# A change to a kernel

A Trainium2 kernel in raw Bass. Each change is traced through the code before it is run; then its result is given, and at the end why.

## The inputs

From the reference program:

~~~python
D_MODEL = 1024
BATCH = 1
SEQ = 256
DEPTH = 1
GRID_W = 64
CTX_LEN = 256
EPS = 1e-6
ROPE_THETA = 10000.0
Q_BLOCK = 128
DIFF_HEADS = 4
DIFF_HEAD_DIM = 64
DIFF_V_DIM = 2 * DIFF_HEAD_DIM
DIFF_WIDTH = DIFF_HEADS * DIFF_V_DIM
DIFF_SCALE = DIFF_HEAD_DIM ** -0.5
MLA_HEADS = 4
MLA_NOPE = 128
MLA_ROPE = 64
MLA_V = 128
MLA_Q_RANK = 256
MLA_KV_RANK = 128
MLA_WIDTH = MLA_HEADS * MLA_V
MLA_SCALE = (MLA_NOPE + MLA_ROPE) ** -0.5
MIX_WIDTH = DIFF_WIDTH + MLA_WIDTH
ROPE_PAIRS = DIFF_HEAD_DIM // 4
IN_SPLITS = (DIFF_HEADS * 2 * DIFF_HEAD_DIM,
             DIFF_HEADS * 2 * DIFF_HEAD_DIM,
             DIFF_HEADS * DIFF_V_DIM,
             MLA_Q_RANK,
             MLA_KV_RANK,
             MLA_ROPE)
IN_COLS = sum(IN_SPLITS)
N_EXPERTS = 32
TOP_K = 4
D_FF = 1024
SWIGLU_LIMIT = 7.0
SWIGLU_ALPHA = 1.702
MOE_BLOCK = 128
POOL_WINDOWS = (2, 4, 8, 16)
POOL_GROUP = D_MODEL // 8
POOL_WIDTH = len(POOL_WINDOWS) * POOL_GROUP
DIL_HEADS_PER_GROUP = 4
S5_CH = 16
def setup_inputs(seed=0):
    out = dict(first_inputs(seed))
    for name, value in second_inputs(seed + 1).items():
        if name != "x":
            out[name + "_2"] = value
    return out
def setup_inputs(seed=0):
    import zlib
    import numpy as np
    out = dict(_drawn_inputs(seed))
    spreads = {}
    factors = {'attn_norm_w': 3.099,
     'q_norm_w': 8.0,
     'kv_norm_w': 8.0,
     'lambda_q1': 3.338,
     'lambda_q2': 200.0,
     'lambda_k2': 3.135,
     'subln_w': 3.532,
     'router_b': 10.663,
     'b1': 8.0,
     'b2': 8.0,
     'attn_norm_g_2': 4.152,
     'pool_scale_2': 6.681,
     's5_a_re_2': 64.0,
     's5_a_im_2': 31.4,
     's5_log_dt_2': 33.096,
     's5_b_re_2': 43.752,
     's5_b_im_2': 44.896,
     's5_c_re_2': 44.16,
     's5_c_im_2': 43.416,
     'ffn_norm_g_2': 13.331,
     'final_norm_g_2': 22.829,
     'rel_bias_2': 3.505}
    for name, (base, spread) in spreads.items():
        noise = np.random.default_rng([zlib.crc32(name.encode()), seed]).standard_normal(out[name].shape)
        drawn = base * np.exp(spread * noise) if base else spread * noise
        out[name] = jnp.asarray(drawn.astype(out[name].dtype))
    for name, factor in factors.items():
        out[name] = (out[name] * factor).astype(out[name].dtype)
    return out
~~~

## The kernel

This version passes the check below. Parts that the changes do not touch are left out, as marked.

~~~python
from contextlib import ExitStack
import concourse.bass as bass
from concourse import mybir
ALU = mybir.AluOpType
ACT = mybir.ActivationFunctionType
F32 = mybir.dt.float32
AX_X = mybir.AxisListType.X
EPS = 1e-6
NS = 8
NX = 7
N1 = 4
SLOT = 2048
WHOLE = [(0, 1), (2, 3), (4, 5), (6, 7), (NS + 6, NS + 5), (NS + 4, NS + 3), (NS + 2, NS + 1), (NS + NX, NS + NX + 1), (NS + NX + 2, NS + NX + 3)]
NE = 32
S = 128
# ... lines 16 to 19 left out
    at = 0
# ... lines 21 to 33 left out
        one = Waits(self.eng)
        one.seen = dict(self.seen)
        return one
    def wait_ge(self, sem, value):
        if value > self.seen.get(id(sem), 0):
            self.eng.wait_ge(sem, value)
            self.seen[id(sem)] = value
# ... lines 41 to 43 left out
    def count(self, ins):
        ins.then_inc(self.sem, 1)
        self.n += 1
        return self.n
    def wait(self):
        self.waits.wait_ge(self.sem, self.n)
class Group:
    def __init__(self, bank, n, room, use):
        self.bank, self.n, self.room, self.use = bank, n, room, use
class Load:
    def __init__(self, slot, fill, after, src, m, n, rank=None, added=0, part=None):
        self.added, self.part, self.slots = added, part, None
        self.slot, self.fill, self.after, self.src, self.m, self.n, self.rank = slot, fill, after, src, m, n, rank
# ... lines 57 to 63 left out
        self.banks, self.at = list(banks), -1
# ... lines 65 to 67 left out
    def group(self, key, bank=None, moved=True, parts=1):
        bank = self.next_bank() if bank is None else bank
        self.n += parts
        room = self.uses[bank]
        self.uses[bank] += 1 if moved else 0
        self.groups[key] = Group(bank, self.n, room, self.uses[bank])
        return bank
# ... lines 75 to 87 left out
    def weight(self, key, src, n, per=4, homes=None):
# ... lines 89 to 95 left out
        first = slots[0]
        self.fills[first] = self.fills.get(first, 0) + 1
        after = max(self.spent_at.get(i, 0) for i in slots)
# ... lines 99 to 111 left out
        for one in self.weights[key][1]:
# ... lines 113 to 117 left out
        old = self.homes[k:] + self.homes[:k]
        self.homes, self.turn, self.held = old[:len(old) - fresh] + self.held + old[len(old) - fresh:], 0, []
    def spent(self, key):
        for one in self.weights[key][1]:
            self.spent_at[one.slot] = self.n
def build(nc, I, out):
    ctx = ExitStack()
    with ctx:
# ... lines 126 to 136 left out
        AR = 30280
        TOP = AR - 2048
        arena = sb("arena", AR)
        PS = ctx.enter_context(nc.psum_tensor("PS", [128, 4096], F32))
# ... lines 141 to 149 left out
        at = [0, 0]
# ... lines 151 to 179 left out
        ident = C("ident")
        xv = xT[:, :].rearrange("p (k t) -> p k t", k=8)
        pe_done = sem("pe_done")
        moved = [sem(f"bank_moved{i}") for i in range(8)]
# ... lines 184 to 198 left out
        plan = Plan(range(NS))
        plan.rotate(range(8))
        G, T, RMS = plan.groups, plan.ticks, {}
        def psum(key, a=0, b=512):
            g = G[key].bank * 512
            return PS[:, g + a:g + b]
        def rms_plan(key, K, n, bank=None):
# ... lines 206 to 294 left out
        sums = {}
# ... lines 296 to 325 left out
        ROPE_FROM = {"dq": (128, 0, 256), "dk": (128, 256, 512), "kr": (64, 256, 512), "qr": (64, 0, 256)}
        ROTS_PRE = {"score": [0, 1, 2, 3], "turn": [4], "value": [5], "mcol": [6]}
        pre_turns = {k: -1 for k in ROTS_PRE}
        ROPES, PBUF = [s[1:] for s in PRE if s[0] == "rope"], []
# ... lines 330 to 412 left out
        TURNS = [s for s in PRE if s[0] == "turn"]
# ... lines 414 to 439 left out
            def room(g):
                w.wait_ge(moved[g.bank], g.room)
# ... lines 442 to 1030 left out
        at[0] = KEPT_TOP
# ... lines 1032 to 1062 left out
        plan.homes = [(4, 5), (6, 7)] + [(NS + i, NS + i - 1) for i in (6, 4, 2)] + [(NS, NS + NX + N1)]
        plan.held = [(0, 1), (2, 3)]
        plan.turn = 0
# ... lines 1066 to 1120 left out
        def plan_experts(x, p, steps):
            p.rotate(range(4, 8))
            for s in steps:
# ... lines 1124 to 1151 left out
                elif kind == "down":
                    for k in range(0, 8, 2):
                        if k % 4 == 0 and not (fixed and k == 0):
                            at = slice(k * 128, k * 128 + 512)
# ... lines 1156 to 1193 left out
        more = Plan([])
        more.homes = WHOLE[:7] + [(NS, NS + NX + N1)]
# ... lines 1196 to 1198 left out
        MORE.pe_done, MORE.moved, MORE.slot_in = sem("pe_done_more"), [sem(f"bank_moved_more{i}") for i in range(8)], {i: sem(f"slot_in_more{i}") for i in sorted({one.slot for one in more.loads})}
        EXPERTS.pe_done, EXPERTS.moved, EXPERTS.slot_in = pe_done, moved, slot_in
        def tensor_route(pe, w):
            def room(g):
                w.wait_ge(moved[g.bank], g.room)
# ... lines 1204 to 1218 left out
        def tensor_experts(pe, w, x, steps):
# ... lines 1220 to 1223 left out
            def room(g):
                w.wait_ge(x.moved[g.bank], g.room)
# ... lines 1226 to 1231 left out
            for s in steps:
                kind = s[0]
                if kind == "gather":
# ... lines 1235 to 1239 left out
                    for c in range(2):
                        room(g_of["gx", i, c])
                        for j in range(4):
                            for t in range(2):
                                f = (2 * c + j // 2) * 256
                                of = hm[t][:, f:f + 256].rearrange("t (p a) -> t a p", a=2)
                                m = pe.matmul(bank(("gx", i, c), j * S, (j + 1) * S), of[:, j % 2, :], sel[:, t, :], start=t == 0, stop=t == 1, skip_group_check=True)
                        m.then_inc(x.pe_done, 1)
                elif kind == "gates":
                    i = s[1]
                    r0, lanes, first, width = x.units[i]
# ... lines 1251 to 1257 left out
                elif kind == "up":
                    _, i, k = s
                    r0, lanes, first, width = x.units[i]
                    rows = [slice(n * width, (n + 1) * width) for n in range(lanes)]
# ... lines 1262 to 1281 left out
                elif kind == "down":
                    i = s[1]
                    r0, lanes, first, width = x.units[i]
                    rows = [slice(n * width, (n + 1) * width) for n in range(lanes)]
# ... lines 1286 to 1307 left out
                elif kind == "flip":
                    i = s[1]
                    for c in range(2):
                        w.wait_ge(x.acted, 2 * i + c + 1)
                        room(g_of["flip", i, c])
                        for j in range(4):
                            of = um[c].rearrange("t (p a) -> t a p", a=4)
# ... lines 1315 to 1370 left out
        def scalar_experts(act, w, own, x, steps):
# ... lines 1372 to 1375 left out
            for s in steps:
# ... lines 1377 to 1414 left out
                elif kind == "b2":
                    for c in range(4):
                        g = g_of["b2", c]
                        w.wait_ge(pe_done, g.n)
                        act.activation(yacc[:, 2 * c:2 * c + 2, :], bank(("b2", c)).rearrange("p (a b) -> p a b", a=2), ACT.Copy).then_inc(moved[g.bank], 1)
# ... lines 1420 to 1483 left out
        def vector_experts(dve, w, own, x, steps):
# ... lines 1485 to 1488 left out
            for s in steps:
                kind = s[0]
                if kind == "pick":
                    i = s[1]
                    r0, lanes, first, width = x.units[i]
# ... lines 1494 to 1497 left out
                    for t in range(2):
                        io = iota1[:, first:first + width].unsqueeze(1).to_broadcast([128, lanes, width])
                        of = at_of[:, t, r0:r0 + lanes].unsqueeze(2).to_broadcast([128, lanes, width])
# ... lines 1501 to 1505 left out
                elif kind == "gates":
                    i = s[1]
                    r0, lanes, first, width = x.units[i]
# ... lines 1509 to 1516 left out
                    for n in range(lanes):
                        rows = slice(n * width, (n + 1) * width)
# ... lines 1519 to 1579 left out
                    own.count(dve.scalar_tensor_tensor(out=krow[0:32, :], in0=bank(("count",), 0, 32)[0:32, :], scalar=32.0, in1=keyrow[0:32, :], op0=ALU.mult, op1=ALU.add))
                    own.count(dve.tensor_scalar(kcol[0:32, :], bank(("count",), 32, 33)[0:32, :], 32.0, keycol[0:32, :], ALU.mult, ALU.add))
                    dve.tensor_copy(ccol[0:32, :], bank(("count",), 32, 33)[0:32, :]).then_inc(moved[g.bank], 1)
# ... lines 1583 to 1623 left out
        def load_all(sp, w, loads, done, filled):
            known = {}
            for one in loads:
# ... lines 1627 to 1639 left out
                rows = src.rearrange("e (p j) n -> p e (j n)", p=128)[:, :, a:a + one.m * SLOT]
                sp.dma_start(slot_view(one.slot, one.m).unsqueeze(1), rows).then_inc(filled[one.slot], 16)
# ... lines 1642 to 1651 left out
        by_use = sorted(range(NS), key=lambda i: plan.spent_at[i])
        plan.slots, gate_slots, plan.turn = by_use[0:6], by_use[6:], 0
        at[0] = 0
# ... lines 1655 to 1661 stand in the diff
        ysT, ysb, ydl, ypl = take(4, 256), take(4, 256), take(2, 256), take(4, 256)
        Ct, St = take(4, 256), take(4, 256)
        bt, cc = take(2, 512), take(2, 512)
# ... lines 1665 to 1670 stand in the diff
        gst = [slot_view(i).rearrange("p (k t) -> p k t", k=8) for i in gate_slots]
        ct = scr[:, 0:1024].rearrange("p (a b) -> p a b", a=2)
        ctmp = scr[:, 1024:1536]
        hr, xr, xi, tm = [scr[:, i * 512:(i + 1) * 512].rearrange("p (a b) -> p a b", a=2) for i in range(4)]
        g1 = scr[:, 0:1024].rearrange("p (a b) -> p a b", a=4)
        sgl = [scr[:, 1024:1280], scr[:, 1280:1536]]
        dmx, dden = [sm() for _ in range(8)], [sm() for _ in range(8)]
        at[0] = 0
# ... lines 1679 to 1688 left out
        s5_in, tab_in, T_in = sem("s5_factors_in"), sem("tab_in"), [sem(f"T_in{i}") for i in range(2)]
        stick_z, stick_s, stick_e, stick_w = sem("stick_z"), sem("stick_s"), sem("stick_e"), sem("stick_w")
        dil_max, dil_exp, dil_p = sem("dil_max"), sem("dil_exp"), sem("dil_p")
# ... lines 1692 to 1696 left out
        x2_square, ff_root, out_square = sem("x2_square"), sem("ff_root"), sem("out_square")
# ... lines 1698 to 1703 stand in the diff
        def projV_steps(name, c0, n):
            for j in range(0, n, 512):
                for t in range(2):
                    yield [("projV", name, c0, n, j, t)]
        def gate_steps(bi):
            for f in range(8):
                yield [("gate", bi, f)]
        def filler_steps():
            yield from projT_steps("lq", 512, 6)
            yield from projT_steps("lk", 1280, 6)
            yield from projV_steps("lv", 2048, 768)
            yield from projT_steps("pu", 0, 4)
            first = [("poolmix",)]
            for one in gate_steps(2):
                yield first + one
                first = []
            yield from gate_steps(1)
            first = [("poolprod",)]
            for f in range(8):
                yield first + [("branch", 0, f)]
                first = []
        def attention_steps():
            for a in (0, 2):
# ... lines 1727 to 1740 stand in the diff
            for q in range(4):
                for hp in range(2):
                    yield left + [("s5body", q, hp)]
                    left = [("s5out", q, hp)]
                left.append(("s5y", q))
            yield left + [("gelu",)]
# ... lines 1747 to 1751 left out
        for one in projT_steps("sq", 2816, 4):
            POST += one
        put(rec)
        for one in projT_steps("sk", 3328, 4):
# ... lines 1756 to 1758 left out
        for n, one in enumerate(projV_steps("sv", 3840, 512)):
# ... lines 1760 to 1762 left out
        for n, one in enumerate(filler_steps()):
# ... lines 1764 to 1769 left out
        for one in att:
            POST += one
        POST += [("kept", 0, j) for j in range(0, 8, 2)]
        POST += [("glu", f) for f in range(4)]
        POST += [("kept", 1, j) for j in range(0, 8, 2)]
        POST += [("branch", 3, f) for f in range(8)]
        POST += [("x2", 0)]
        for f in range(1, 8):
# ... lines 1778 to 1784 stand in the diff
            turn_of[name] += 1
            return ROTS[name][turn_of[name] % len(ROTS[name])]
# ... lines 1787 to 1793 left out
        for s in POST:
# ... lines 1795 to 1806 left out
            elif kind == "projT":
                _, name, c0, tiles, j = s
# ... lines 1809 to 1815 left out
            elif kind == "projV":
                _, name, c0, n, j, t = s
# ... lines 1818 to 1853 left out
            elif kind == "poolprod":
                plan.weight("pool_w", I["pool_w"], 128)
                for i in range(0, 4, 2):
                    both = from_rot("b")
                    plan.group(("poolp", i), both)
                    plan.group(("poolp", i + 1), both)
                    G["poolp", i + 1].room = G["poolp", i].room
# ... lines 1861 to 1876 stand in the diff
                    s5_bank = from_rot("o")
                for j in range(2):
                    plan.group(s + (j,), from_rot("b"))
# ... lines 1880 to 1902 left out
        plan.slots = oldest[0:2] + gate_slots + oldest[2:]
        plan.turn = 0
# ... lines 1905 to 1931 left out
        plan.group(("outfactor",))
# ... lines 1933 to 1948 stand in the diff
            return 2 * q + hp + 1
        def tensor_post(pe, w):
            def tile(key, k, a, b):
                per, mine = plan.weights[key]
                one = mine[k // per]
# ... lines 1954 to 1956 left out
            def room(g):
                w.wait_ge(moved[g.bank], g.room)
# ... lines 1959 to 1977 left out
            for s in POST:
# ... lines 1979 to 2004 left out
                elif kind == "projT":
                    _, name, c0, tiles, j = s
# ... lines 2007 to 2013 left out
                elif kind == "projV":
                    _, name, c0, n, j, t = s
# ... lines 2016 to 2042 left out
                elif kind == "kept":
                    _, i_, f = s
# ... lines 2045 to 2052 stand in the diff
                            one = G["stick", h, 2]
                            w.wait_ge(moved[one.bank], one.use)
                    room(G[s])
                    for q in range(2):
                        a = (f + q) % 4 * 128
                        for k in range(K):
                            i = pe.matmul(psum(s, q * 256, (q + 1) * 256), tile(("wkept", i_, f // 4), k, a, a + 128), yt[:, k, :], start=k == 0, stop=k == K - 1, skip_group_check=True)
# ... lines 2060 to 2063 left out
                        room(G["poolp", n])
                        pe.matmul(psum(("poolp", n), n % 2 * 256, n % 2 * 256 + 256), tile("pool_w", n, 0, 128), ypl[:, n, :], start=True, stop=True, skip_group_check=True).then_inc(pe_done, 1)
# ... lines 2066 to 2072 stand in the diff
                        room(G[s])
                        pe.matmul(psum(s, 0, 256), sbk[:, h, 0:128], sbq[:, h, :], start=True, stop=True, skip_group_check=True)
                        pe.matmul(psum(s, 256, 384), sbk[:, h, 128:256], sbq[:, h, 128:256], start=True, stop=True, skip_group_check=True).then_inc(pe_done, 1)
                    elif i_ == 1:
# ... lines 2077 to 2079 left out
                        pe.matmul(psum(s, 128, 256), ones, st[:, 256:384], start=False, stop=True, skip_group_check=True)
                        pe.matmul(psum(s, 256, 384), C("tri"), st[:, 256:384], start=True, stop=True, skip_group_check=True).then_inc(pe_done, 1)
                    else:
                        w.wait_ge(stick_w, h + 1)
                        for t in range(2):
                            w.wait_ge(moved[G["sv", 0, t].bank], G["sv", 0, t].use)
# ... lines 2086 to 2147 stand in the diff
                    a = f % 2 * 128
# ... lines 2149 to 2213 left out
        def scalar_post(act, w, own):
            def norm_squares(key, tiles, to):
# ... lines 2216 to 2221 left out
                act.activation(to, psum(("rms", key), 0, 256), ACT.Sqrt, scale=1.0 / 1024, bias=eps).then_inc(moved[g.bank], 1)
            w.wait_ge(pe_done, MAIN_N)
            for k in range(8):
                one = EXPERTS.plan.groups["y", LAST, k // 2]
                w.wait_ge(moved[one.bank], one.use)
                act.activation(xw[:, k, :], xv[:, k, :], ACT.Copy, scale=fin_attn[:, k:k + 1]).then_inc(fin_ready, 1)
            for k in range(8):
                act.activation(sqx[k], xv[:, k, :], ACT.Square).then_inc(fin_square, 1)
            for s in POST:
# ... lines 2231 to 2236 left out
                elif kind == "spread":
                    w.wait_ge(pe_done, g.n)
                    act.activation(rows2, psum(s).rearrange("p (a b) -> p a b", a=2), ACT.Copy).then_inc(moved[g.bank], 1)
                elif kind == "projT":
                    _, name, c0, tiles, j = s
                    w.wait_ge(pe_done, g.n)
                    act.activation(proj_dest(name)[:, j:j + 2, :], psum(s).rearrange("p (a b) -> p a b", a=2), ACT.Copy).then_inc(moved[g.bank], 1)
                elif kind == "projV":
                    _, name, c0, n, j, t = s
                    m = min(512, n - j)
                    w.wait_ge(pe_done, g.n)
                    act.activation(proj_dest(name)[:, t, j:j + m], psum(s, 0, m), ACT.Copy).then_inc(moved[g.bank], 1)
# ... lines 2249 to 2252 left out
                elif kind == "branch":
                    n = T["branch", s[1:]]
                    w.wait_ge(pe_done, g.n)
                    if n > 3:
                        old = BRANCHES[n - 4]
                        if old[1] == 0:
                            w.wait_ge(moved[G[old].bank], G[old].use)
                        else:
                            w.wait_ge(mg_ready, T["mg", old[1:]])
# ... lines 2262 to 2269 stand in the diff
                        if i >= 2:
                            w.wait_ge(stick_w, h - 1)
                        act.activation(z, psum(s, 0, 384), ACT.Copy, scale=128 ** -0.5).then_inc(moved[g.bank], 1)
                        w.wait_ge(moved[g.bank], g.use)
                        own.count(act.activation(e_, z, ACT.Abs))
                        own.wait()
                        own.count(act.activation(e_, e_, ACT.Exp, scale=-1.0))
                        own.wait()
# ... lines 2278 to 2300 stand in the diff
                        w.wait_ge(pe_done, G["poolp", n | 1].n)
                        act.activation(ypl[:, n, :], psum(("poolp", n), n % 2 * 256, n % 2 * 256 + 256), ACT.Copy, scale=Pm("pscale", n)).then_inc(moved[one.bank], 1)
# ... lines 2303 to 2313 left out
                elif kind == "x2":
# ... lines 2315 to 2321 left out
                    act.activation(hw[:, f, :], xv[:, f, :], ACT.Copy, scale=Pm("ffn2_w", f)).then_inc(hw_ready, 1)
            g = G["x2norm",]
            w.wait_ge(pe_done, g.n)
            act.activation(ff_r[0], psum(("x2norm",), 0, 2), ACT.Sqrt, scale=1.0 / 1024, bias=eps).then_inc(moved[g.bank], 1)
            g = G["x2factor",]
            w.wait_ge(pe_done, g.n)
            act.activation(rff, psum(("x2factor",), 0, 256), ACT.Copy).then_inc(moved[g.bank], 1)
# ... lines 2329 to 2341 left out
            for i in range(4):
                w.wait_ge(moved[G["acc", i].bank], G["acc", i].use)
                act.activation(sqf[i].rearrange("p (a b) -> p a b", a=2), xv[:, 2 * i:2 * i + 2, :], ACT.Square).then_inc(out_square, 1)
                for k in range(max(2 * i, 5), 2 * i + 2):
                    w.wait_ge(out_square, i + 1)
                    act.activation(xv[:, k, :], xv[:, k, :], ACT.Copy, scale=Pm("fin2_w", k)).then_inc(out_scaled, 1)
            g = G["outnorm",]
            w.wait_ge(pe_done, g.n)
            act.activation(ff_r[1], psum(("outnorm",), 0, 2), ACT.Sqrt, scale=1.0 / 1024, bias=eps).then_inc(moved[g.bank], 1)
            g = G["outfactor",]
            w.wait_ge(pe_done, g.n)
            act.activation(rff, psum(("outfactor",), 0, 256), ACT.Copy).then_inc(moved[g.bank], 1)
        def vector_post(dve, w, own):
# ... lines 2355 to 2363 left out
            for s in POST:
                kind = s[0]
                g = G.get(s)
                if kind == "norm":
# ... lines 2368 to 2377 left out
                    for n in range(4):
                        dve.tensor_scalar(fin_d[n], ident, fin_r[:, n:n + 1], None, ALU.mult).then_inc(fin_root, 1)
# ... lines 2380 to 2412 left out
                elif kind == "kept":
                    _, i_, f = s
# ... lines 2415 to 2425 left out
                    merged.wait()
# ... lines 2427 to 2441 stand in the diff
                    elif i_ == 1:
                        w.wait_ge(pe_done, g.n)
                        dve.tensor_tensor(z, z, psum(s, 0, 384), ALU.subtract).then_inc(moved[g.bank], 1)
                        w.wait_ge(moved[g.bank], g.use)
                        dve.tensor_tensor(z, z, C("mneg"), ALU.add).then_inc(stick_e, 1)
# ... lines 2447 to 2484 stand in the diff
                    def v32(v):
# ... lines 2486 to 2488 left out
                    own.count(dve.tensor_tensor(v32(cc[:, 0, :]), v32(ct[:, 0, :]), b32(cfr), ALU.mult))
# ... lines 2490 to 2499 left out
                elif kind == "s5body":
                    _, q, hp = s
# ... lines 2502 to 2534 left out
                    dve.tensor_tensor(xr, xr, tm, ALU.add).then_inc(s5_h, 1)
# ... lines 2536 to 2556 left out
            def factor(n, key):
# ... lines 2558 to 2564 left out
                dve.tensor_scalar(ffd[0], ident, ff_r[n][:, 0:1], None, ALU.mult).then_inc(ff_root, 1)
                dve.tensor_scalar(ffd[1], ident, ff_r[n][:, 1:2], None, ALU.mult).then_inc(ff_root, 2)
# ... lines 2567 to 2606 left out
        def pool_post(pool, w, own):
            experts_done(w)
            w.wait_ge(skew_out, 16)
            for s in POST:
# ... lines 2611 to 2619 left out
                elif s[0] == "s5body" and s[2] and s[1] < 3:
# ... lines 2621 to 2623 left out
                    for v, x in enumerate((Ct, St)):
                        pool.dma_start(x, tabs[q + 1, v].rearrange("p (a b) -> p a b", a=4)).then_inc(tab_in, 16)
                elif s[0] == "bias_of":
# ... lines 2627 to 2634 stand in the diff
                        pool.dma_start(Tr[hs % 2][:, a, :], rows.rearrange("(p n) -> p n", n=383)[:, 0:256]).then_inc(T_in[hs % 2], 16)
# ... lines 2636 to 2664 left out
        slot_in.update((i, sem(f"slot_in{i}")) for i in sorted({one.slot for one in plan.loads}))
# ... lines 2666 to 2684 left out
        def vector(dve):
# ... lines 2686 to 2691 left out
            with dve.If(dve.value_load(most[0:1, 0:1], min_val=0, max_val=512) > S):
                inside = Waits(dve)
                first_done(inside)
                mine = Order(inside, dve_own_more)
                mine.count(dve.memset(yacc, 0.0))
                mine.wait()
# ... lines 2698 to 2732 left out
        def sync(sp):
# ... lines 2734 to 2746 left out
            for i, (mine, more_of) in enumerate(((2, 0), (4, 0), (5, 1), (5, 3))):
                w.wait_ge(out_ready, mine)
# ... lines 2749 to 2797 left out
    for g, (win, dil) in enumerate(((128, 1), (512, 4), (2048, 16))):
# ... lines 2799 to 2848 left out
~~~

## The check

Each version is built for the chip and then run in the instruction-level simulator with its race detector on. The run must end, and the outputs must be finite and agree with the reference within bounds. A version can fail by a data race, a semaphore race, a deadlock, NaN or inf, wrong values, a read of memory that it has not written, or a refusal by the build. The simulator fills memory that was never written with NaN and refuses most reads of bytes that still belong to an earlier tile.

## Change 1, to the kernel above

~~~diff
--- before.py
+++ after.py
@@ -1655,7 +1655,9 @@
         rows2 = take(2, 256)
         xn = take(8, 256)
         us = take(4, 256)
+        sb_at = at[0]
         sbq, sbk, sbv = take(4, 256), take(4, 256), take(2, 512)
+        dil_more = arena[:, sb_at:sb_at + 3072]
         dlq, dlk, dlv = take(6, 256), take(6, 256), take(2, 768)
         pu = take(4, 256)
         Tr = [take(3, 256) for _ in range(2)]
@@ -1665,6 +1667,8 @@
         scr = take(2048)
         wide = [take(768) for _ in range(2)]
         turned = [take(768) for _ in range(2)]
+        dil_x = wide + [dil_more[:, i * 768:(i + 1) * 768] for i in range(2)]
+        dil_t = turned + [dil_more[:, i * 768:(i + 1) * 768] for i in (2, 3)]
         mgf = take(2048)
         mg = mgf.rearrange("p (k t) -> p k t", k=8)
         gs = [take(256) for _ in range(3)]
@@ -1698,6 +1702,9 @@
         out_pair, out_scaled, out_ready, out_more = sem("out_pair"), sem("out_scaled"), sem("out_ready"), sem("out_more")
         hw_ready, hn_ready, post_root = sem("hw_ready"), sem("hn_ready"), sem("post_root")
         POST = []
+        DUOS = [(p, t) for p in range(2) for t in range(2)]
+        DILS = [(2 * p + q, t) for p, t in DUOS for q in range(2)]
+        SHARES = [[(q, g, g * 128) for g in range(3)] for q in range(2)], [[(q, g, g * 256) for g in range(2)] for q in range(2)] + [[(q, 2, 0)] for q in range(2)]
         def projT_steps(name, c0, tiles):
             for j in range(0, tiles, 2):
                 yield [("projT", name, c0, tiles, j)]
@@ -1727,14 +1734,24 @@
                 for i in range(3):
                     for h in (a, a + 1):
                         yield [("stick", h, i)]
-            first = []
-            for hs in range(4):
-                if hs in (1, 2):
-                    first.append(("bias_of", hs + 1))
-                for i in range(3):
-                    for t in range(2):
-                        yield first + [("dil", hs, t, i)]
-                        first = []
+            turns = {u: [[("dturn", 2 * u[0] + q, u[1])] for q in range(2)] for u in DUOS}
+            a, b, c, d = DUOS
+            yield [("dscore",) + a]
+            yield []
+            yield [("dscore",) + b]
+            yield from turns[a]
+            yield [("dval",) + a]
+            yield [("bias_of", 2), ("bias_of", 3)] + turns[b][0]
+            yield turns[b][1]
+            yield [("dscore",) + c]
+            yield [("dval",) + b]
+            yield []
+            yield from turns[c]
+            yield [("dscore",) + d]
+            yield [("dval",) + c]
+            yield []
+            yield from turns[d]
+            yield [("dval",) + d]
         def recurrence_steps():
             yield [("s5init",), ("bias_of", 0), ("bias_of", 1)]
             left = []
@@ -1778,7 +1795,6 @@
             POST += [("x2", f), ("x2sum", f - 1)]
         KEPT = {0: (2, 768, 4), 1: (1, 512, 2)}
         BRANCH = {0: (0, 4), 3: (1280, 4)}
-        PARTS = [(0, 3)], [(0, 2), (2, 3)]
         ROTS = {"f": [0, 1], "a": [2, 3, 4], "b": [5, 6], "o": [7]}
         turn_of = {k: -1 for k in ROTS}
         def from_rot(name):
@@ -1861,16 +1877,14 @@
                 plan.spent("pool_w")
             elif kind == "stick":
                 plan.group(s, from_rot("a"))
-            elif kind == "dil":
-                _, hs, t, i = s
-                if i == 0:
-                    for a, _ in PARTS[t]:
-                        plan.group(s + (a,), from_rot("a"))
-                elif i == 1:
-                    for a in range(0, 3 * (t + 1), 3):
-                        plan.group(s + (a,), from_rot("a"))
-                else:
-                    plan.group(s, from_rot("a"))
+            elif kind == "dscore":
+                for n in range(len(SHARES[s[2]])):
+                    plan.group(s + (n,), from_rot("f" if n == 3 else "a"))
+            elif kind == "dturn":
+                for a in range(0, 3 * (s[2] + 1), 3):
+                    plan.group(s + (a,), from_rot("a"))
+            elif kind == "dval":
+                plan.group(s, from_rot("a"))
             elif kind == "s5body":
                 _, q, hp = s
                 if hp == 0:
@@ -1933,16 +1947,7 @@
         xw = mg
         fin_d = [gs[n // 2][:, n % 2 * 128:n % 2 * 128 + 128] for n in range(4)]
         sqx = [(wide + turned)[k // 3][:, k % 3 * 256:k % 3 * 256 + 256] for k in range(8)]
-        wide_of, kinds = {}, [s for s in POST if s[0] in ("stick", "dil") and s[-1] == 0]
-        for i, s in enumerate(kinds):
-            wide_of[s[:-1]] = i
-        turned_of = {}
-        for s in POST:
-            if (s[0] == "stick" and s[-1] == 0) or (s[0] == "dil" and s[-1] == 1):
-                turned_of[s[:-1]] = len(turned_of)
-        AT_WIDE, AT_TURNED = list(wide_of), list(turned_of)
         BRANCHES = [s for s in POST if s[0] == "branch"]
-        DILS = [s[1:3] for s in POST if s[0] == "dil" and s[-1] == 0]
         def proj_dest(name):
             return {"us": us, "sq": sbq, "sk": sbk, "lq": dlq, "lk": dlk, "pu": pu, "sv": sbv, "lv": dlv}[name]
         def s5_key(q, hp):
@@ -2045,8 +2050,8 @@
                     K = KEPT[i_][2]
                     yt = ydl if i_ else ysb
                     if i_:
-                        for hs, t in DILS:
-                            one = G["dil", hs, t, 2]
+                        for u in DUOS:
+                            one = G[("dval",) + u]
                             w.wait_ge(moved[one.bank], one.use)
                     else:
                         for h in range(4):
@@ -2066,7 +2071,7 @@
                 elif kind == "stick":
                     _, h, i_ = s
                     hc = slice(h * 128, h * 128 + 128)
-                    st = turned[turned_of["stick", h] % 2]
+                    st = turned[h % 2]
                     if i_ == 0:
                         for name in ("sq", "sk"):
                             w.wait_ge(moved[G[name, h].bank], G[name, h].use)
@@ -2086,62 +2091,69 @@
                         room(G[s])
                         pe.matmul(psum(s, 0, 256), sbv[:, 0, hc], st[:, 0:256], start=True, stop=False, skip_group_check=True)
                         pe.matmul(psum(s, 128, 256), sbv[:, 1, hc], st[:, 256:384], start=False, stop=True, skip_group_check=True).then_inc(pe_done, 1)
-                elif kind == "dil":
-                    _, hs, t, i_ = s
-                    rows = slice((hs % 2) * 64, (hs % 2) * 64 + 64)
-                    nk, nb = 128 * (t + 1), 3 * (t + 1)
-                    unit = ("dil", hs, t)
-                    x = wide[wide_of[unit] % 2]
-                    if i_ == 0:
-                        for a, e in PARTS[t]:
-                            room(G[s + (a,)])
-                            for g in range(a, e):
-                                h = g * 4 + hs
-                                for name in ("lq", "lk"):
-                                    w.wait_ge(moved[G[name, h // 2].bank], G[name, h // 2].use)
-                                i = pe.matmul(psum(s + (a,), (g - a) * nk, (g - a + 1) * nk), dlq[rows, h // 2, t * 128:(t + 1) * 128], dlk[rows, h // 2, 0:nk], start=True, stop=True, skip_group_check=True)
-                            i.then_inc(pe_done, 1)
-                    elif i_ == 1:
-                        w.wait_ge(dil_p, DILS.index((hs, t)) + 1)
+                elif kind == "dscore":
+                    _, p, t = s
+                    nk = 128 * (t + 1)
+                    for name in ("lq", "lk"):
+                        for g in range(3):
+                            w.wait_ge(moved[G[name, 2 * g + p].bank], G[name, 2 * g + p].use)
+                    for n in range(len(SHARES[t])):
+                        room(G[s + (n,)])
+                    for g in range(3):
+                        for q in range(2):
+                            n, c = [(n, c) for n, share in enumerate(SHARES[t]) for q_, g_, c in share if (q_, g_) == (q, g)][0]
+                            rows = slice(q * 64, q * 64 + 64)
+                            i = pe.matmul(psum(s + (n,), c, c + nk), dlq[rows, 2 * g + p, t * 128:(t + 1) * 128], dlk[rows, 2 * g + p, 0:nk], start=True, stop=True, skip_group_check=True)
+                            if (q, g, c) == SHARES[t][n][-1]:
+                                i.then_inc(pe_done, 1)
+                elif kind == "dturn":
+                    _, hs, t = s
+                    n = DILS.index((hs, t))
+                    w.wait_ge(dil_p, n + 1)
+                    for a in range(0, 3 * (t + 1), 3):
+                        room(G[s + (a,)])
+                        for b in range(3):
+                            i = pe.transpose(psum(s + (a,), b * 128, (b + 1) * 128), dil_x[n % 4][:, (a + b) * 128:(a + b + 1) * 128], ident)
+                        i.then_inc(pe_done, 1)
+                elif kind == "dval":
+                    _, p, t = s
+                    nb = 3 * (t + 1)
+                    for q in range(2):
                         for a in range(0, nb, 3):
-                            room(G[s + (a,)])
-                            for b in range(3):
-                                i = pe.transpose(psum(s + (a,), b * 128, (b + 1) * 128), x[:, (a + b) * 128:(a + b + 1) * 128], ident)
-                            i.then_inc(pe_done, 1)
-                    else:
-                        pt = turned[turned_of[unit] % 2]
-                        for a in range(0, nb, 3):
-                            one = G[unit + (1, a)]
+                            one = G["dturn", 2 * p + q, t, a]
                             w.wait_ge(moved[one.bank], one.use)
-                        for j in (0, 512):
-                            for n in range(2):
-                                w.wait_ge(moved[G["lv", j, n].bank], G["lv", j, n].use)
-                        room(G[s])
-                        for b in range(nb):
-                            g, kb = b // (t + 1), b % (t + 1)
-                            h = g * 4 + hs
-                            i = pe.matmul(psum(s, 0, 128)[rows, :], dlv[:, kb, h * 64:(h + 1) * 64], pt[:, b * 128:(b + 1) * 128], start=b == 0, stop=b == nb - 1, skip_group_check=True)
-                        i.then_inc(pe_done, 1)
+                    for j in (0, 512):
+                        for n in range(2):
+                            w.wait_ge(moved[G["lv", j, n].bank], G["lv", j, n].use)
+                    room(G[s])
+                    for b in range(nb):
+                        g, kb = b // (t + 1), b % (t + 1)
+                        for q in range(2):
+                            h = g * 4 + 2 * p + q
+                            pt = dil_t[DILS.index((2 * p + q, t)) % 4]
+                            i = pe.matmul(psum(s, 0, 128)[q * 64:q * 64 + 64, :], dlv[:, kb, h * 64:(h + 1) * 64], pt[:, b * 128:(b + 1) * 128], start=b == 0, stop=b == nb - 1, skip_group_check=True)
+                    i.then_inc(pe_done, 1)
                 elif kind == "s5body":
                     _, q, hp = s
                     w.wait_ge(s5_in, 64)
                     w.wait_ge(moved[G["us", q].bank], G["us", q].use)
                     for j in range(2):
-                        n = hp * 2 + j
                         room(G[s + (j,)])
-                        for v in range(2):
+                    for v in range(2):
+                        for j in range(2):
+                            n = hp * 2 + j
                             i = pe.matmul(psum(s + (j,), v * 256, (v + 1) * 256), bt[32 * n:32 * n + 32, v, q * 128:(q + 1) * 128], us[32 * n:32 * n + 32, q, :], start=True, stop=True, skip_group_check=True)
-                        i.then_inc(pe_done, 1)
+                            if v:
+                                i.then_inc(pe_done, 1)
                 elif kind == "s5out":
                     _, q, hp = s
                     w.wait_ge(s5_h, s5_key(q, hp))
                     room(G[s])
-                    for j in range(2):
-                        n = hp * 2 + j
-                        o = psum(s, 0, 256)[32 * n:32 * n + 32, :]
-                        c = slice((q * 4 + n) * 32, (q * 4 + n) * 32 + 32)
-                        pe.matmul(o, cc[:, 0, c], hr[:, j, :], start=True, stop=False, skip_group_check=True)
-                        i = pe.matmul(o, cc[:, 1, c], xr[:, j, :], start=False, stop=True, skip_group_check=True)
+                    for v, of in enumerate((hr, xr)):
+                        for j in range(2):
+                            n = hp * 2 + j
+                            c = slice((q * 4 + n) * 32, (q * 4 + n) * 32 + 32)
+                            i = pe.matmul(psum(s, 0, 256)[32 * n:32 * n + 32, :], cc[:, v, c], of[:, j, :], start=v == 0, stop=v == 1, skip_group_check=True)
                     i.then_inc(pe_done, 1)
                 elif kind == "glu":
                     f = s[1]
@@ -2262,8 +2274,7 @@
                     act.activation(gs[(n - 1) % 3], psum(s, 0, 256), ACT.Sigmoid).then_inc(gate_s, 1)
                 elif kind == "stick":
                     _, h, i_ = s
-                    unit = ("stick", h)
-                    i = wide_of[unit]
+                    i = h
                     z, e_ = wide[i % 2][:, 0:384], wide[i % 2][:, 384:768]
                     if i_ == 0:
                         w.wait_ge(pe_done, g.n)
@@ -2278,23 +2289,28 @@
                         act.activation(e_, e_, ACT.Ln, bias=1.0).then_inc(stick_z, 1)
                     elif i_ == 1:
                         w.wait_ge(stick_e, h + 1)
-                        act.activation(turned[turned_of[unit] % 2][:, 0:384], z, ACT.Exp).then_inc(stick_w, 1)
-                elif kind == "dil":
-                    _, hs, t, i_ = s
+                        act.activation(turned[h % 2][:, 0:384], z, ACT.Exp).then_inc(stick_w, 1)
+                elif kind == "dscore":
+                    _, p, t = s
+                    for q in range(2):
+                        n = DILS.index((2 * p + q, t))
+                        w.wait_ge(dil_max, n + 1)
+                        xx = dil_x[n % 4][:, 0:384 * (t + 1)]
+                        act.activation(xx, xx, ACT.Exp, bias=dmx[n], accum_out=dden[n]).then_inc(dil_exp, 1)
+                elif kind == "dturn":
+                    _, hs, t = s
                     n = DILS.index((hs, t))
-                    unit = ("dil", hs, t)
-                    if i_ == 0:
-                        w.wait_ge(dil_max, n + 1)
-                        xx = wide[wide_of[unit] % 2][:, 0:384 * (t + 1)]
-                        act.activation(xx, xx, ACT.Exp, bias=dmx[n], accum_out=dden[n]).then_inc(dil_exp, 1)
-                    elif i_ == 1:
-                        i = turned_of[unit]
-                        old = AT_TURNED[i - 2]
-                        for a in range(0, 3 * (t + 1), 3):
-                            one = G[s + (a,)]
-                            w.wait_ge(pe_done, one.n)
-                            w.wait_ge(pe_done, G[old + (2,)].n)
-                            act.activation(turned[i % 2][:, a * 128:(a + 3) * 128], psum(s + (a,), 0, 384), ACT.Copy).then_inc(moved[one.bank], 1)
+                    if n < 2:
+                        w.wait_ge(pe_done, G["stick", 2 + n, 2].n)
+                    elif n < 4:
+                        w.wait_ge(pe_done, G["stick", 3, 2].n)
+                    else:
+                        old = DILS[n - 4]
+                        w.wait_ge(pe_done, G["dval", old[0] // 2, old[1]].n)
+                    for a in range(0, 3 * (t + 1), 3):
+                        one = G[s + (a,)]
+                        w.wait_ge(pe_done, one.n)
+                        act.activation(dil_t[n % 4][:, a * 128:(a + 3) * 128], psum(s + (a,), 0, 384), ACT.Copy).then_inc(moved[one.bank], 1)
                 elif kind == "poolprod":
                     for n in range(4):
                         one = G["poolp", n]
@@ -2427,15 +2443,13 @@
                     merged.count(dve.tensor_tensor(mg[:, f:f + 2, :], mg[:, f:f + 2, :], gk, ALU.add))
                 elif kind == "stick":
                     _, h, i_ = s
-                    unit = ("stick", h)
-                    i = turned_of[unit]
-                    z, e_ = wide[wide_of[unit] % 2][:, 0:384], wide[wide_of[unit] % 2][:, 384:768]
-                    st = turned[i % 2][:, 0:384]
+                    z, e_ = wide[h % 2][:, 0:384], wide[h % 2][:, 384:768]
+                    st = turned[h % 2][:, 0:384]
                     if i_ == 0:
                         w.wait_ge(rest_in, 16)
                         w.wait_ge(stick_z, h + 1)
-                        if i >= 2:
-                            w.wait_ge(pe_done, G[AT_TURNED[i - 2] + (2,)].n)
+                        if h >= 2:
+                            w.wait_ge(pe_done, G["stick", h - 2, 2].n)
                         own.count(dve.scalar_tensor_tensor(out=st, in0=z, scalar=0.0, in1=e_, op0=ALU.max, op1=ALU.add))
                         own.wait()
                         dve.tensor_tensor(st, st, C("m01"), ALU.mult).then_inc(stick_s, 1)
@@ -2447,38 +2461,46 @@
                     else:
                         w.wait_ge(pe_done, g.n)
                         dve.tensor_copy(ysb[:, h, :], psum(s, 0, 256)).then_inc(moved[g.bank], 1)
-                elif kind == "dil":
-                    _, hs, t, i_ = s
-                    unit = ("dil", hs, t)
-                    n, nk = DILS.index((hs, t)), 128 * (t + 1)
-                    i = wide_of[unit]
-                    x = wide[i % 2]
-                    if i_ == 0:
-                        old = AT_WIDE[i - 2]
-                        if old[0] == "stick":
-                            w.wait_ge(stick_w, old[1] + 1)
-                        else:
-                            w.wait_ge(pe_done, G[old + (1, 3 * old[2])].n)
-                        w.wait_ge(T_in[hs % 2], 48 * (hs // 2 + 1))
-                        for a, e in PARTS[t]:
-                            one = G[s + (a,)]
-                            w.wait_ge(pe_done, one.n)
-                            dve.scalar_tensor_tensor(out=x[:, a * nk:e * nk].rearrange("p (g n) -> p g n", n=nk), in0=psum(s + (a,), 0, (e - a) * nk).rearrange("p (g n) -> p g n", n=nk), scalar=0.125,
-                                                     in1=Tr[hs % 2][:, a:e, 256 - nk:256], op0=ALU.mult, op1=ALU.add).then_inc(moved[one.bank], 1)
-                        for a, _ in PARTS[t]:
-                            w.wait_ge(moved[G[s + (a,)].bank], G[s + (a,)].use)
-                        xx = x[:, 0:3 * nk]
-                        own.count(dve.tensor_reduce(dmx[n], xx, AX_X, ALU.max))
-                        own.wait()
-                        dve.tensor_scalar(dmx[n], dmx[n], -1.0, None, ALU.mult).then_inc(dil_max, 1)
+                elif kind == "dscore":
+                    _, p, t = s
+                    nk, n0 = 128 * (t + 1), DILS.index((2 * p, t))
+                    if n0 == 0:
+                        w.wait_ge(stick_w, 4)
+                    elif n0 == 2:
+                        w.wait_ge(pe_done, G["stick", 3, 2].n)
+                    else:
+                        old = DILS[n0 - 3]
+                        w.wait_ge(pe_done, G["dturn", old[0], old[1], 3 * old[1]].n)
+                    for q in range(2):
+                        w.wait_ge(T_in[q], 48 * (p + 1))
+                    for n, share in enumerate(SHARES[t]):
+                        one = G[s + (n,)]
+                        w.wait_ge(pe_done, one.n)
+                        for q in sorted({q for q, g, c in share}):
+                            mine = [(g, c) for q_, g, c in share if q_ == q]
+                            (g0, c0), m = mine[0], len(mine)
+                            i = dve.scalar_tensor_tensor(out=dil_x[(n0 + q) % 4][:, g0 * nk:(g0 + m) * nk].rearrange("p (g n) -> p g n", n=nk), in0=psum(s + (n,), c0, c0 + m * nk).rearrange("p (g n) -> p g n", n=nk), scalar=0.125,
+                                                         in1=Tr[q][:, g0:g0 + m, 256 - nk:256], op0=ALU.mult, op1=ALU.add)
+                            if q == share[-1][0]:
+                                i.then_inc(moved[one.bank], 1)
+                            else:
+                                own.count(i)
+                    own.wait()
+                    for n in range(len(SHARES[t])):
+                        w.wait_ge(moved[G[s + (n,)].bank], G[s + (n,)].use)
+                    for q in range(2):
+                        dve.tensor_reduce(dmx[n0 + q], dil_x[(n0 + q) % 4][:, 0:3 * nk], AX_X, ALU.max, negate=True).then_inc(dil_max, 1)
+                    for q in range(2):
+                        n = n0 + q
+                        xx = dil_x[n % 4][:, 0:3 * nk]
                         w.wait_ge(dil_exp, n + 1)
                         own.count(dve.reciprocal(dden[n], dden[n]))
                         own.wait()
                         dve.tensor_scalar(xx, xx, dden[n], None, ALU.mult).then_inc(dil_p, 1)
-                    elif i_ == 2:
-                        rows = slice((hs % 2) * 64, (hs % 2) * 64 + 64)
-                        w.wait_ge(pe_done, g.n)
-                        dve.tensor_copy(ydl[rows, hs // 2, t * 128:(t + 1) * 128], psum(s, 0, 128)[rows, :]).then_inc(moved[g.bank], 1)
+                elif kind == "dval":
+                    _, p, t = s
+                    w.wait_ge(pe_done, g.n)
+                    dve.tensor_copy(ydl[:, p, t * 128:(t + 1) * 128], psum(s, 0, 128)).then_inc(moved[g.bank], 1)
                 elif kind == "s5init":
                     def b32(v):
                         return v.unsqueeze(2).to_broadcast([128, 16, 32])
@@ -2627,8 +2649,8 @@
                     hs = s[1]
                     if hs >= 2:
                         for t in range(2):
-                            for a, _ in PARTS[t]:
-                                one = G["dil", hs - 2, t, 0, a]
+                            for n in range(len(SHARES[t])):
+                                one = G["dscore", 0, t, n]
                                 w.wait_ge(moved[one.bank], one.use)
                     for a in range(3):
                         rows = skew[a * 4 + hs, :, :].rearrange("p n -> (p n)")[127:127 + 128 * 383]
~~~

### Trace

1. The hunks, in order.
   - `sb_at` and `dil_more` alias the 3072 columns of `sbq, sbk, sbv`.
   - `dil_x` and `dil_t` become four buffers each: `wide`/`turned` plus four 768-column pieces of the alias.
   - `DUOS`, `DILS` and `SHARES` give pairs, unit order and bank shares.
   - `attention_steps` yields `dscore`, `dturn`, `dval`; `bias_of` 2 and 3 move.
   - The planner drops `PARTS`; one share goes to the "f" banks 0 and 1.
   - `wide_of` and `turned_of` go; stick uses `h % 2`.
   - The `kept` wait, PE, ACT, DVE and Pool branches are rewritten. `s5body` and `s5out` matmuls are interleaved.

2. Alias arithmetic. 1024 + 1024 + 1024 = 3072. `dil_x[2]` is 0:768 (sbq). `dil_x[3]` is 768:1536 (end of sbq, half of sbk). `dil_t[2]` is 1536:2304 (rest of sbk, start of sbv). `dil_t[3]` is 2304:3072 (sbv). The body of `take` is left out; the sum holds if it advances `at[0]` by the product of its sizes. No arena growth.

3. Unit numbers. `DILS` = (0,0),(1,0),(0,1),(1,1),(2,0),(3,0),(2,1),(3,1). `n0` is 0, 2, 4, 6 for the four duos, and `n % 4` gives pairs 0,1 / 2,3 / 0,1 / 2,3.

4. Can a `dil_x` write overtake an old reader?
   - Duo a writes `wide`; its wait is `stick_w, 4`. Each Exp in stick step 1 reads z, so all four have read. `e_` was read earlier on DVE, before `stick_s`, with the Exp chain after it.
   - Duo b writes the sbq/sbk bytes; it waits `G["stick", 3, 2].n`. PE emits all stick score matmuls before that one and the Trainium skill states that matmuls complete in program order.
   - Duo c: `DILS[1]`, the wait is dturn (1,0) group 0, after dturn (0,0).
   - Duo d: `DILS[3]`, the wait is dturn (1,1) group 3, its last. Closed.

5. ACT's earlier writes of sbq, sbk, sbv: PE waited on `moved` of sq, sk and sv before the stick matmuls, so pe_done carries the order to DVE and ACT. Closed.

6. `dil_t` writes by ACT. n = 0 waits stick (2,2) for `turned[0]`, n = 1 waits stick (3,2) for `turned[1]`, n = 2, 3 wait stick (3,2), which reads `sbv`. n = 4, 5 wait dval (0,0); n = 6, 7 wait dval (0,1). Each dval is the sole PE reader of its pair. Closed.

7. Were `wide_of["stick", h]` and `turned_of` equal to h? The stick yields run a = 0 with h = 0, 1, then a = 2 with h = 2, 3, so the index was h. The wait on `h - 2` names the same unit as `AT_TURNED[i - 2]` did.

8. pe_done counts. Planner order for t = 1 is shares 0,1,2,3. PE runs g outer, q inner: the last matmul of share 0 is (g1,q0), share 1 (g1,q1), share 2 (g2,q0), share 3 (g2,q1). For t = 0 both shares end at g = 2, q 0 then 1. Matches. In `s5body` the increments fall at v = 1, j 0 then 1, the planned order.

9. Bank safety on PE. Rows 0:64 and 64:128 are different row tiles, and the Trainium skill's PSUM page says different row tiles must not write one bank at once. Each share holds one q only, and its bank is distinct: three "a" banks and one "f" bank for t = 1, two "a" banks for t = 0. `s5body` keeps one row tile per bank, the two "b" banks alternating. Closed.

10. Do the interleaved accumulations in `dval` and `s5out` clear each other? In `dval`, q = 0 writes partitions 0:64 and q = 1 64:128 of one bank; in `s5out` j picks separate 32-partition quadrants. The Trainium skill's PSUM page makes the zero region bank × quadrants written and calls groups in different quadrants independent. The contraction is over all 128 rows, so these are column tiles, allowed on one bank. Each `start` falls on its own first matmul. Closed.

11. DVE dscore operands. t = 1, share 0: c0 = 0, m = 2, 512 columns, output 0:512. Share 2: c0 = 0, m = 1, output 512:768, `Tr[q][:, 2:3, 0:256]`. t = 0: 384 columns, `Tr[..., 128:256]`. One input is in PSUM, one in SBUF, both starting at partition 0. Every share has one q, so each instruction increments `moved` and none takes the `own.count` arm.

12. Read after write: before the reduce, DVE waits on `moved` of every share. `negate=True` replaces the multiply by -1.0; read as negating the result it gives the same -max in `dmx[n]`. `dil_max` counts n0 + 1 then n0 + 2, what ACT waits for. `dil_exp` gates the reciprocal, `own.wait()` gates its use, `dil_p` gates the transposes.

13. Layout. dturn block a + b is g(t+1) + kb, the same b that dval splits into g and kb. `h = g*4 + 2p + q`, and `h // 2` is 2g + p, used for `dlq`/`dlk` with rows by q. `ydl[:, p, ...]` takes both halves, as `hs // 2` and `hs % 2` did. Values agree.

14. Bias tables. `bias_of` 2 and 3 follow dscore b in POST. Pool waits for `moved` of every share of dscore (0,0) and (0,1), all readers of `Tr[0]` and `Tr[1]`. DVE had waited for 48 on each semaphore, so the second 48 cannot mix with the first. Duo c waits for 96, issued earlier in POST. Closed.

15. Deadlock. The order is score a, score b, turns a, val a, bias and turns b, score c, val b, turns c, score d, val c, turns d, val d. Every wait points to an earlier POST entry, or within one entry runs PE, DVE, ACT, DVE. Taking all rooms first needs only earlier evacuations, since the banks of an entry differ. The "f" room of share 3 waits for an earlier filler group moved by its consumer. The rooms order the `moved` increments of a bank even though DVE now joins there.

16. Projections. The first dscore stands at the yield where the first dil stood and needs the same lq/lk tiles; the first dval comes one yield later than its old counterpart. The merge loop is left out; empty yields are harmless if it appends lists.

17. `kept` 1 waits on all four dval groups, which cover all `ydl` bytes.

18. Weighing. No fault follows from the printed lines. The riskiest new access is the score write of duo b over sbq and sbk; `w.wait_ge(pe_done, G["stick", 3, 2].n)` closes it. The remaining doubt is in unprinted `take` and merge code. The forecast is a pass.

Verdict before the run: it passes the check (chance of passing: 83 in 100).

### Result

The version passed the check. It also gave the right result on a Trainium2 chip.

## Why change 1 passed

A near version failed with a data race:

~~~text
PsumBankConflict: PSUM bank conflict (core 0): PE WRITE(PS) and the earlier PE WRITE(PS) both use PSUM bank 3, partitions 0-31, and nothing orders them: the earlier instruction is PE instruction #3118 and engine PE is only synchronized with PE instructions through #3089. PSUM collision: two Tensor Engine matmuls from different row tiles (stationary operands at SBUF partitions 0 and 64, tiling mode 64x128) write the same PSUM bank quadrant (partitions 0-127 and 0-127) without ordering. The PE array runs different row tiles of one tiling mode concurrently; on trn2 this is NRT error 1004 (PSUM_COLLISION) at 4 or more fp32 columns per matmul and silently wrong sums at 1-2 columns.
[cut]
~~~

From that version to this one:

~~~diff
--- before.py
+++ after.py
@@ -1705,5 +1705,5 @@
         DUOS = [(p, t) for p in range(2) for t in range(2)]
         DILS = [(2 * p + q, t) for p, t in DUOS for q in range(2)]
-        SHARES = [[(q, g, g * 128) for g in range(3)] for q in range(2)], [[(q, g, g * 256) for g in range(2)] for q in range(2)] + [[(q, 2, q * 256) for q in range(2)]]
+        SHARES = [[(q, g, g * 128) for g in range(3)] for q in range(2)], [[(q, g, g * 256) for g in range(2)] for q in range(2)] + [[(q, 2, 0)] for q in range(2)]
         def projT_steps(name, c0, tiles):
             for j in range(0, tiles, 2):
@@ -1880,5 +1880,5 @@
             elif kind == "dscore":
                 for n in range(len(SHARES[s[2]])):
-                    plan.group(s + (n,), from_rot("a"))
+                    plan.group(s + (n,), from_rot("f" if n == 3 else "a"))
             elif kind == "dturn":
                 for a in range(0, 3 * (s[2] + 1), 3):
~~~

The easiest place to break was the new `dscore` loop on PE, which issues q = 0 and q = 1 next to each other. Their stationary operand `dlq[rows, ...]` starts at partition 0 or 64, so they are different row tiles. The PSUM page says different row tiles must not write one bank at the same time; matmul program order does not prevent it.

`[(q, 2, 0)] for q in range(2)` gives each q of g = 2 its own share, so every share holds one q. `from_rot("f" if n == 3 else "a")` puts the fourth share outside banks 2, 3 and 4, so the four banks of a t = 1 entry are distinct. A bank is reused only after `room(G[s + (n,)])`.

In the near version the third t = 1 share held both q, at columns 0 and 256 of one "a" bank. Its message reports two PE writes on bank 3, an "a" bank, from stationary partitions 0 and 64 in mode 64x128. The instruction ids are not tied to lines, but the lines that differ only split that share and move its q = 1 half to an "f" bank, so the pair lies in it; it is the only t = 1 share that mixed q, and no t = 0 share did. Different columns did not help, because the rule goes by bank and quadrant.

The trace in hindsight. The forecast was right. Step 9 decided it: it names the row-tile rule and finds one q per share and four distinct banks. Step 18 ranked the sbq/sbk reuse as the riskiest access instead, while the near version broke on the row tiles. Step 2 rested on the left-out body of `take`, step 16 on the left-out merge loop, and step 15 on left-out consumers of the "f" banks. Step 12 guessed the meaning of `negate=True`. The pass on the simulator and the right result on the chip settle these for this kernel.

To carry over. When matmuls with stationary operands at different start partitions are interleaved on TensorE, list the bank of each and check that two row tiles of one tiling mode never write one bank and quadrant without an ordering wait or an explicit drain between them; separate columns are not enough.
